# A change to a kernel

A Trainium2 kernel in Tile. Each change is traced through the code before it is run; then its result is given, and at the end why.

## The inputs

From the reference program:

~~~python
D_MODEL = 1024
BATCH = 1
SEQ = 1024
DEPTH = 1
MIX_WIDTH = D_MODEL
PLE_DIM = 256
DA_WIDTH = MIX_WIDTH // 2
DA_HEADS = 4
DA_V_DIM = DA_WIDTH // DA_HEADS
DA_HEAD_DIM = DA_V_DIM // 2
ROT_DIM = DA_HEAD_DIM // 4
ROPE_THETA = 500000.0
Q_BLOCK = 128
HG_WIDTH = MIX_WIDTH - DA_WIDTH
HG_HEADS = 4
HG_KEY_DIM = HG_WIDTH // HG_HEADS
HG_VAL_DIM = HG_WIDTH // HG_HEADS
CHUNK = 64
D_FF = 2816
CONV_WIDTH = 3
EPS = 1e-6
IN_SPLIT_SIZES = (
    DA_HEADS * 2 * DA_HEAD_DIM,
    DA_HEADS * 2 * DA_HEAD_DIM,
    DA_HEADS * DA_V_DIM,
    HG_HEADS * HG_KEY_DIM,
    HG_HEADS * HG_KEY_DIM,
    HG_HEADS * HG_KEY_DIM,
    HG_HEADS * HG_VAL_DIM,
    HG_HEADS * HG_VAL_DIM,
)
IN_COLS = sum(IN_SPLIT_SIZES)
IN_SPLIT_POINTS = tuple(int(c) for c in np.cumsum(IN_SPLIT_SIZES)[:-1])
HEAD_DIM = 64
CONV_HEADS = 4
ATTN_HEADS = 8
SGU_HEADS = 4
CONV_W = CONV_HEADS * HEAD_DIM
ATTN_W = ATTN_HEADS * HEAD_DIM
SGU_W = SGU_HEADS * HEAD_DIM
D_MIX = CONV_W + ATTN_W + SGU_W
def setup_inputs(seed=0):
    out = dict(first_inputs(seed))
    for name, value in second_inputs(seed + 1).items():
        if name != "x":
            out[name + "_2"] = value
    return out
def setup_inputs(seed=0):
    import zlib
    import numpy as np
    out = dict(_drawn_inputs(seed))
    spreads = {}
    factors = {'lam_q1': 64.0,
     'hg_lb_gamma': 3.104,
     'ffn_conv_b': 5.149,
     'norm_ple_g': 6.537,
     'q_norm_g_2': 5.144,
     'k_norm_g_2': 7.132,
     'sgu_norm_g_2': 6.376,
     'sgu_b_2': 4.696,
     'norm3_g_2': 36.358}
    for name, (base, spread) in spreads.items():
        noise = np.random.default_rng([zlib.crc32(name.encode()), seed]).standard_normal(out[name].shape)
        drawn = base * np.exp(spread * noise) if base else spread * noise
        out[name] = jnp.asarray(drawn.astype(out[name].dtype))
    for name, factor in factors.items():
        out[name] = (out[name] * factor).astype(out[name].dtype)
    return out
~~~

## The kernel

This version passes the check below. Parts that the changes do not touch are left out, as marked.

~~~python
from contextlib import ExitStack
import numpy as np
import concourse.bass as bass
from concourse import mybir
F32 = mybir.dt.float32
F32R = mybir.dt.float32r
I32 = mybir.dt.int32
U8 = mybir.dt.uint8
AF = mybir.ActivationFunctionType
ALU = mybir.AluOpType
AX = mybir.AxisListType
PSUM = bass.MemoryType.PSUM
# ... lines 13 to 15 left out
D = 1024
KD = 8
# ... lines 18 to 24 left out
LAT = dict(stack=0, da_head=0, da_t=724, da_step=3405, da_end=0, hg_load=2324, hg_q=2358, hg_gate=12790,
# ... lines 26 to 30 left out
A_BASE = dict(q=0, k=4, v=8, hq=12, hm=16, hn=20, vh=24, hg=28)
A_ORDER = [(k[:-1], int(k[-1])) for k in (
    "q0 k0 hq0 v0 q1 k1 hg0 v2 q3 q2 hq1 hg1 k2 vh0 hn0 k3 "
    "vh2 hm0 hm1 hg2 hq3 hm2 hq2 hn1 hn2 hm3 hg3 hn3").split()]
B_BASE = dict(b=0, c=2, h=4, q=6, k=10, s=14, u=18, w=20)
B_ORDER = [(k[:-1], int(k[-1])) for k in (
    "q0 k0 u0 s2 q1 w0 u1 s0 b1 h0 k1 b0 c0 k2 c1 q2 "
    "h1 k3 q3").split()]
COLS = {}
# ... lines 40 to 48 left out
def weight_order():
# ... lines 50 to 64 left out
    parts = []
    for n in FF_PARTS:
        parts.append(list(range(k, k + n)))
# ... lines 68 to 70 left out
    for j, n in enumerate(FF_PARTS):
# ... lines 72 to 75 left out
    for j in range(len(parts)):
        upto = parts[j][-1] + 1
        if j + 1 < len(parts):
            upto += 1
        while emitted < upto:
# ... lines 81 to 122 left out
class Kern:
    def __init__(self, tc, aps, dbg=None, upto=None):
# ... lines 125 to 134 left out
        self.halt = next(i for i, e in enumerate(self.seq) if e[0] == "w_ff2")
# ... lines 136 to 144 left out
    def U(self, name, dt=F32):
        return self.upool.tile([P, S], dt, tag="u", name=name)
    def col(self, name, i=0):
        o, _ = COLS[name]
        return self.cols[:, o + i:o + i + 1]
    def _w_dma(self, pool=None):
        mat, b, _ = self.seq[self.ndma]
# ... lines 152 to 155 left out
    def _w_slots(self):
        out, c = [], 0
        for i, (_, _, n) in enumerate(self.seq):
# ... lines 159 to 163 left out
    def _w_split(self, using):
# ... lines 165 to 168 left out
        raw = self.raws.pop(i)
        nc.scalar.activation(out=self.WH[:, s], in_=raw, func=AF.Copy)
        eng = nc.vector if i % 8 == 7 or i < 3 or self.fast else nc.gpsimd
        eng.tensor_tensor(out=self.WL[:, s], in0=raw, in1=self.WH[:, s].bitcast(F32), op=ALU.subtract)
        self.nsplit += 1
        return True
    def w_use(self, mat, b, n=1, ahead=2):
# ... lines 176 to 179 left out
        while ahead and self.ndma <= min(self.nsplit + 1, last):
            self._w_dma()
        for j in range(i, min(i + n + ahead, last + 1)):
            if j < i + n:
                using.add(self.ring[j])
            elif j == i + n + BRK and not (n == 1 and self.seq[j - 1][2] == 2):
                break
            if self.nsplit == j:
                while self.ndma <= j:
# ... lines 189 to 193 left out
    def run_hooks(self, now=False):
        if self.hooks and (now or not self.ordered):
            self.hooks.pop(0)()
            self.log("h")
    def strip(self, s, off, KT, xH, xL, evac, alloc=None, wide=None):
        nc = self.nc
        both = wide() if wide else None
        for h in range(2):
            hs = slice(h * 512, (h + 1) * 512)
            ps = both[:, hs] if wide else (alloc or self.ps_d)()
# ... lines 204 to 217 left out
            if not wide:
                evac(h, ps)
            elif h:
                evac(0, both[:, 0:512])
                evac(1, ps)
            yield 1300
    def token_pair(self, s, xH, xL, evac):
        nc = self.nc
        for t in range(8):
            ps = self.ps_d()[:, 0:256]
            ts = slice(t * P, (t + 1) * P)
            i = 0
            for k in range(KD):
# ... lines 231 to 241 left out
            evac(t, ps)
            yield 24 * 109
    def ps_d(self):
# ... lines 245 to 250 left out
    def merge_in(self, order, *chains):
        chains = dict(zip("012", map(iter, chains)))
        def piece(c):
# ... lines 254 to 257 left out
            r = next(chains[c], None) if c in chains else WAIT
# ... lines 259 to 266 left out
        while chains:
# ... lines 268 to 270 left out
    def merge(self, dense, *aux):
# ... lines 272 to 275 left out
        while more or live:
            ran = False
            for e in live:
                if e[0] <= now:
                    r = next(e[1], None)
                    if r != WAIT:
                        self.log("12"[list(aux).index(e[1])])
                    if r is None:
                        live.remove(e)
                    elif r == WAIT:
# ... lines 286 to 293 left out
            r = next(dense, None) if more and hold <= now else WAIT
# ... lines 295 to 298 left out
            elif isinstance(r, tuple):
                hold = now + r[1]
            elif r != WAIT:
# ... lines 302 to 306 left out
    W_CLASS = dict(P1="11", P2="21", P3="22", P4="T4", P5="T1", P6="T2", P7="T3")
    def wino_begin(self, units, lead):
# ... lines 309 to 315 left out
        for i, (u, k) in enumerate(order):
# ... lines 317 to 321 left out
        self.wq = dict(units=units, order=order, sts=[{} for _ in units], n=0, slot=lambda i: (first + i) % 8, loads=loads, lead=lead)
    def wino_ready(self, upto):
        q = self.wq
        def load(upto):
            while q["loads"] and q["loads"][0][0] <= upto:
                _, u, key = q["loads"].pop(0)
                mat, b = q["units"][u]
                t = self.U("raw_b") if key == "b" else self.rawpool.tile([P, 1024], F32, tag="raw", name="raw_a")
                self.nc.sync.dma_start(out=t, in_=self.aps[mat][b + (key == "b")])
                q["sts"][u][key] = t
                t = None
# ... lines 333 to 361 stand in the diff
        elif k == "P4":
            src = b[:, hi]
        else:
            src = st["s3"][:, hi]
        WH, WL = (w.rearrange("p r (h c) -> p (r h) c", h=2)[:, slot] for w in (self.WH, self.WL))
        nc.scalar.activation(out=WH, in_=src, func=AF.Copy)
        eng = nc.gpsimd if k in ("P1", "P2") and not self.fast else nc.vector
        eng.tensor_tensor(out=WL, in0=src, in1=WH.bitcast(F32), op=ALU.subtract)
        if k == "P5":
            st["s"] = st["a"] = None
        elif k == "P4":
# ... lines 373 to 379 stand in the diff
        n = len(order)
        WH, WL = (w.rearrange("p r (h c) -> p (r h) c", h=2) for w in (self.WH, self.WL))
        ps = {}
        last = len(q["units"]) - 1
        for i, (u, k) in enumerate(order):
            self.wino_ready(i)
            slot = q["slot"](i)
            own = {"P1": "a", "P6": "a", "P7": "a", "P4": "a", "P2": "b", "P5": "d", "P3": "d"}[k]
            fresh = k in ("P1", "P2", "P5")
            if fresh:
                ps[u, own] = banks[own]()
            bank = ps[u, own]
            cls = X[self.W_CLASS[k]]
            for j in range(4):
                wh, wl = WH[:, slot, j * P:(j + 1) * P], WL[:, slot, j * P:(j + 1) * P]
                h, l = cls[j][:, 0:512], cls[j][:, 512:1024]
                for e, (x, y) in enumerate(((wh, h), (wl, h), (wh, l))):
                    nc.tensor.matmul(bank, x, y, start=(fresh and j == 0 and e == 0), stop=(j == 3 and e == 2), skip_group_check=True)
            cls = h = l = None
            if u == last:
                X.pop(self.W_CLASS[k])
            evac(u, k, bank)
            if k in ("P2", "P4", "P3"):
# ... lines 403 to 411 stand in the diff
    def rstd_a(self, a, y, u):
        nc = self.nc
        nc.scalar.activation(out=y, in_=a, func=AF.Ln)
        nc.scalar.activation(out=y, in_=y, func=AF.Exp, scale=-0.5)
        nc.scalar.activation(out=u, in_=y, func=AF.Square, scale=0.5 ** 0.5)
    def rstd_b(self, a, y, u):
        nc = self.nc
        nc.vector.scalar_tensor_tensor(out=u, in0=u, scalar=-1.0, in1=a, op0=ALU.mult, op1=ALU.mult)
        nc.vector.scalar_tensor_tensor(out=y, in0=u, scalar=1.5, in1=y, op0=ALU.add, op1=ALU.mult)
    def set_ln(self):
        if self.aset != "ln":
# ... lines 423 to 428 left out
    def sum_steps(self, sq, width, out, ones, gap, apply=None):
        nc = self.nc
        halves = [slice(h * 512, (h + 1) * 512) for h in range(2)]
        self.set_ln()
        ps = self.ps_n()
        for hs in halves:
            nc.tensor.matmul(ps[:, hs], ones, sq[:, hs], start=True, stop=True)
        a, y, u = sq, out, self.U("rs_u")
        for hs in halves:
            nc.vector.tensor_scalar(out=a[:, hs], in0=ps[:, hs], scalar1=1.0 / width, scalar2=EPS, op0=ALU.mult, op1=ALU.add)
            self.rstd_a(a[:, hs], y[:, hs], u[:, hs])
        yield 1716, gap
        for hs in halves:
            self.rstd_b(a[:, hs], y[:, hs], u[:, hs])
            if apply is not None:
                apply(hs)
    def head_norm(self, x, width, ones, apply):
# ... lines 446 to 448 left out
        R = self.U("hn_R")
        yield from self.sum_steps(sq, width, R, ones, LAT["n_r"], lambda hs: apply(R, hs))
        yield 0, 0
    def hook_steps(self, steps):
        def go():
            if next(steps, None) is not None:
                self.hooks.append(go)
        self.hooks.append(go)
    def norm_tile(self, st, m, xm, gname):
        late = self.norm_parts(st, m, xm, gname)
        if "late" in st:
            st.pop("late")()
        st["late"] = late
        self.norm_square(st, m, xm)
        if m == KD - 1:
            st.pop("late")()
    def norm_parts(self, st, m, xm, gname):
        nc = self.nc
        g = self.col(gname, m)
        H = self.U(f"xH{m}", F32R)
        L = self.U(f"xL{m}", F32R)
        nc.scalar.activation(out=H, in_=xm, func=AF.Copy, scale=g)
        st["H"].append(H)
# ... lines 472 to 478 stand in the diff
            nc.scalar.activation(out=st["acc"], in_=xm, func=AF.Square)
        else:
            sq = self.U("sq")
# ... lines 482 to 488 stand in the diff
        nc = self.nc
        lo, hi = slice(0, 512), slice(512, 1024)
        X, late = st["X"], st["late"]
        i = m // 2
        nc.sync.dma_start(out=spill, in_=xm)
        t = self.U("xg")
        nc.scalar.activation(out=t, in_=xm, func=AF.Copy, scale=self.col(gname, m))
        def high(cls, src):
            c = self.U("x" + cls, F32R)
            nc.scalar.activation(out=c[:, lo], in_=src, func=AF.Copy)
            X.setdefault(cls, []).append(c)
# ... lines 500 to 517 stand in the diff
        w = dict(e=st.pop("even"), t=t)
        def t2():
# ... lines 520 to 548 stand in the diff
        nc.scalar.activation(out=H, in_=x, func=AF.Copy)
        (eng or nc.vector).tensor_tensor(out=L, in0=x, in1=H.bitcast(F32), op=ALU.subtract)
        return H, L
    def build(self):
        tc, nc = self.tc, self.nc
        with ExitStack() as ctx:
            pool = lambda name, bufs, **kw: ctx.enter_context(tc.tile_pool(name=name, bufs=bufs, **kw))
            cst = pool("cst", 1)
            self.rawpool = pool("raw", 2)
            ring = pool("ring", 1)
            self.upool = pool("u", 41)
            self.spool = pool("s", 1)
# ... lines 561 to 585 left out
    def consts(self):
# ... lines 587 to 597 left out
        nc.vector.tensor_reduce(out=sm, in_=pr, axis=AX.X, op=ALU.add)
# ... lines 599 to 601 left out
        nc.vector.tensor_tensor(out=self.nlam, in0=sm[:, 1:2], in1=sm[:, 0:1], op=ALU.subtract)
# ... lines 603 to 605 left out
        o, _ = COLS["gamma"]
# ... lines 607 to 610 left out
        for l in range(2):
            nc.vector.tensor_tensor(out=e[:, :, l], in0=gm[:, :, l], in1=mx, op=ALU.subtract)
# ... lines 613 to 651 left out
    def scale_tables(self):
        nc = self.nc
        nc.gpsimd.tensor_tensor(out=self.SR, in0=self.SR, in1=self.R, op=ALU.mult)
        nc.gpsimd.tensor_tensor(out=self.CR, in0=self.CR, in1=self.R, op=ALU.mult)
    def r_columns(self):
        nc = self.nc
        ps = self.ps_n()
        for t in range(8):
            ts = slice(t * P, (t + 1) * P)
            nc.tensor.transpose(ps[:, ts], self.R[:, ts], self.ident)
        nc.vector.tensor_copy(out=self.Rc, in_=ps.rearrange("p (t c) -> p t c", t=8)[:, :, 0])
        self.done.add("Rc")
    def block1_mix(self):
# ... lines 665 to 668 left out
        with tc.tile_pool(name="psA", bufs=1, space=PSUM) as psA:
            self.ps_o = self.ps_t = lambda: psA.tile([P, 512], F32, tag="t", name="ps_t", bufs=2)
            self.ps_s = self.ps_n = lambda: psA.tile([P, 1024], F32, tag="s", name="ps_s", bufs=2)
            self.ones = self.cst.tile([P, P], F32, name="ones")
            nc.vector.memset(self.ones, 1.0)
            self.one_col = self.ones[:, 0:1]
            self.Rc = self.cst.tile([P, 8], F32, name="Rc")
            ps = self.ps_t()[:, 0:P]
            for i in range(16):
                nc.tensor.matmul(ps, self.ones, self.ones, start=True, stop=True)
            ps = None
            self.set_ln()
            st = dict(H=[], L=[])
            xt = []
            for m in range(KD):
# ... lines 684 to 693 left out
            self.st = dict(H=[], L=[])
# ... lines 695 to 700 left out
    def dense_mix(self, st, xt):
        nc = self.nc
        for m in range(KD):
# ... lines 704 to 706 left out
            if m > 1:
                self.norm_square(st, m - 2, xt[m - 2], nc.vector)
        for m in range(KD - 2, KD):
            self.norm_square(st, m, xt[m], nc.vector)
# ... lines 711 to 716 left out
    def dense_in(self, st):
        nc = self.nc
        xH, xL = st.pop("H"), st.pop("L")
# ... lines 720 to 724 left out
        def rope(key):
            raw = self.raw_qk[key]
            while not rots:
                yield 0, 0
            rot = rots.pop(0)
# ... lines 730 to 737 left out
            self.done.add(key)
        def qk_evac(key):
            raw = self.raw_qk[key] = self.U("raw_" + key)
            def evac(h, ps):
                nc.scalar.copy(out=raw[:, h * 512:(h + 1) * 512], in_=ps)
                if h:
                    self.hook_steps(rope(key))
            return evac
        def qk(c, key):
            return self.strip(self.w_use("w_in", c), 0, KD, xH, xL, qk_evac(key))
        def first(cs, keys):
            ss = self.first_slots
            wide = self.ps_s()
            ps = [[wide[:, 0:512], wide[:, 512:1024]], [self.ps_d(), self.ps_d()]]
            for k in range(KD):
                for s_, p in zip(ss, ps):
                    wh, wl = self.WH[:, s_, k * P:(k + 1) * P], self.WL[:, s_, k * P:(k + 1) * P]
                    for h in range(2):
                        hs = slice(h * 512, (h + 1) * 512)
                        for i, (a, b) in enumerate(((wh, xH[k]), (wl, xH[k]), (wh, xL[k]))):
                            nc.tensor.matmul(p[h], a, b[:, hs], start=(k == 0 and i == 0), stop=(k == KD - 1 and i == 2))
            mine, self.hooks = self.hooks, [self.r_columns, self.rope_tables, self.scale_tables, self.consts]
            for key, p in reversed(list(zip(keys, ps))):
                ev = qk_evac(key)
# ... lines 762 to 769 left out
        def v_da(j):
            def evac(t, ps):
                nc.scalar.activation(out=self.vda[t][:, j * 256:(j + 1) * 256], in_=ps, func=AF.Copy, scale=self.Rc[:, t:t + 1])
            while "Rc" not in self.done:
                yield WAIT
            yield from self.token_pair(self.w_use("w_in", 8 + 2 * j, 2), xH, xL, evac)
# ... lines 776 to 778 left out
        def v_hg(j):
            dst = []
            def evac(t, ps):
# ... lines 782 to 786 left out
            while "Rc" not in self.done:
                yield WAIT
            yield from self.token_pair(self.w_use("w_in", 24 + 2 * j, 2), xH, xL, evac)
        def hg(c, i):
            box = []
            def evac(h, ps):
# ... lines 793 to 795 left out
                nc.vector.tensor_tensor(out=box[0][:, hs], in0=ps, in1=self.R[:, hs], op=ALU.mult)
                if h:
                    nc.sync.dma_start(out=self.scr_hg[i], in_=box[0])
            return self.strip(self.w_use("w_in", c), 0, KD, xH, xL, evac)
# ... lines 800 to 802 left out
        for n, (kind, i) in enumerate(A_ORDER[2:]):
# ... lines 804 to 812 left out
            if kind == "vh":
                yield from v_hg(i // 2)
                key, full = "hv", 2
            else:
                yield from hg(c, 4 * i + ("hq", "hm", "hn", "hg").index(kind))
                key, full = f"hg{i}", 4
            count[key] = count.get(key, 0) + 1
            if count[key] == full:
                self.done.add(key)
    def stack(self, src, scale, roles, out):
        nc = self.nc
        lo = self.U("stk_lo", F32R) if roles == "stationary" else None
        for m in range(2):
            a, b = slice(64 * m, 64 * m + 64), slice(64 - 64 * m, 128 - 64 * m)
            H = self.U(f"stk{m}", F32R)
            nc.scalar.activation(out=H[a], in_=src[a], func=AF.Copy, scale=scale)
            L = lo if lo is not None else self.U(f"stkl{m}", F32R)
            nc.vector.scalar_tensor_tensor(
                out=L[a], in0=src[a], scalar=scale, in1=H[a].bitcast(F32), op0=ALU.mult, op1=ALU.subtract)
            nc.gpsimd.dma_start(out=H[b], in_=L[a] if lo is not None else H[a])
            if lo is not None:
# ... lines 834 to 838 left out
    def diff_attention(self):
# ... lines 840 to 842 left out
        def finish(h, o_raw):
            def apply(R, hs):
                nc.vector.scalar_tensor_tensor(out=o_raw[:, hs], in0=o_raw[:, hs], scalar=self.g08, in1=R[:, hs], op0=ALU.mult, op1=ALU.mult)
# ... lines 846 to 848 left out
            return self.head_norm(o_raw, P, self.ones, apply)
# ... lines 850 to 869 left out
        def back(n):
            while len(pend) > n:
                pd = pend.pop(0)
# ... lines 873 to 880 left out
        for h in range(4):
            while not {f"q{h}", f"k{h}", "consts"} <= self.done:
                yield WAIT
            A, B = [], []
            yield from self.stack(self.raw_qk.pop(f"q{h}"), 0.125, "stationary", A)
            yield from back(1)
            yield from self.stack(self.raw_qk.pop(f"k{h}"), 1.0, "moving", B)
# ... lines 888 to 891 left out
            for i in range(8):
                while "vda" not in self.done:
                    yield WAIT
                pd = pend.pop(0) if len(pend) == 2 else None
# ... lines 896 to 902 left out
                for m in range(2):
                    sc = self.ps_s()
                    for hf in range(2):
                        hs = slice(hf * 512, (hf + 1) * 512)
                        nc.tensor.matmul(sc[:, hs], A[m][:, qs], B[m][0][:, hs], start=True, stop=False)
                        nc.tensor.matmul(sc[:, hs], A[m][:, qs], B[m][1][:, hs], start=False, stop=True)
                    nc.vector.tensor_reduce(out=nm[:, m:m + 1], in_=sc, axis=AX.X, op=ALU.max, negate=True)
# ... lines 910 to 926 left out
                if ended is not None:
                    if i > 0 and next(ended, None) is None:
# ... lines 929 to 931 left out
        A = B = None
# ... lines 933 to 939 left out
    def hgrn(self):
        nc = self.nc
        while "da_s" not in self.done or "hv" not in self.done:
# ... lines 943 to 955 left out
        def gather(K, Q, m):
            out = []
            for X, left, right in ((K, "N", "M"), (Q, "M", "N")):
                x = self.U("gather")
                xv = x.rearrange("p (b two m) -> p b two m", two=2, m=m)
                for side, d in enumerate((left, right)):
                    v = X[d].rearrange("p (b two m) -> p b two m", two=2, m=m)[:, :, side]
# ... lines 963 to 965 left out
        def fin(h, o_raw, sg):
            parts = []
            def apply(R, hs):
                nc.vector.tensor_tensor(out=o_raw[:, hs], in0=o_raw[:, hs], in1=R[:, hs], op=ALU.mult)
                if h > 1:
                    if not parts:
                        parts.extend((self.U(f"oh{h}H", F32R), self.U(f"oh{h}L", F32R)))
                    H, L = parts
                    nc.scalar.activation(out=H[:, hs], in_=o_raw[:, hs], func=AF.Copy)
                    nc.vector.tensor_tensor(out=L[:, hs], in0=o_raw[:, hs], in1=H[:, hs].bitcast(F32), op=ALU.subtract)
                if hs.start:
                    self.dbg(f"o_hg{h}", [o_raw])
                    self.oT[4 + h] = tuple(parts) or o_raw
                    self.done.add(f"ohg{h}")
            steps = self.head_norm(o_raw, P, self.ones, apply)
            yield next(steps)
# ... lines 982 to 998 left out
        tail = loaded = ahead = None
        for h in range(4):
# ... lines 1001 to 1038 left out
            for li, m in enumerate(LEVELS):
# ... lines 1040 to 1052 left out
                if tail is not None and li > 0 and next(tail, None) is None:
                    tail = None
# ... lines 1055 to 1109 left out
            tail = fin(h, o_raw, sg)
# ... lines 1111 to 1113 left out
    def add_x(self, m):
        def evac(h, ps):
# ... lines 1116 to 1118 left out
    def dense_out(self):
        nc = self.nc
        self.x = []
        def load_x():
            m = len(self.x)
            if m < KD:
                self.x.append(self.U(f"xr{m}"))
                nc.sync.dma_start(out=self.x[m], in_=self.aps["xT"][m])
        while "da" not in self.done:
            yield WAIT
        for h in range(4):
            t = self.U("oda")
            nc.sync.dma_start(out=t, in_=self.scr_oda[h])
            self.oT[h] = self.split(t, f"od{h}", eng=nc.gpsimd if h % 2 else nc.vector)
        t = None
        load_x()
        load_x()
        yield 0, LAT["out"]
        blk = 0
        for j, ks in enumerate(([0, 1, 2, 3], [4, 5], [6, 7])):
            if j:
                while f"ohg{2 * j - 1}" not in self.done:
                    yield WAIT
                split = False
                for k in ks:
                    if not isinstance(self.oT[k], tuple):
                        self.oT[k] = self.split(self.oT[k], f"oh{k}", eng=nc.gpsimd if k % 2 else nc.vector)
                        split = True
                if j < 2 and split:
                    yield 0, LAT["out_hg"]
            n = len(ks)
            for b in range(n):
                s = self.w_use("w_out", blk)
                blk += 1
                for i in range(8 // n):
                    m = 8 // n * b + i
                    yield from self.strip(s, i * n * P, n, [self.oT[k][0] for k in ks], [self.oT[k][1] for k in ks], self.add_x(m))
                    load_x()
                    if j == 2:
                        self.norm_tile(self.st, m, self.x[m], "ffn_g")
            for k in ks:
                self.oT.pop(k)
    def ffn1(self):
        tc, nc = self.tc, self.nc
        with tc.tile_pool(name="psF", bufs=1, space=PSUM) as psF:
            self.ps_n = lambda: psF.tile([P, 1024], F32, tag="n", name="ps_n")
            al = lambda: psF.tile([P, 512], F32, tag="f", name="ps_f", bufs=4)
            self.merge(self.dense_ffn1(al))
        self.dbg("x_ffn", self.x)
    def dense_ffn1(self, al):
# ... lines 1169 to 1171 left out
        def gate_up(m):
            a = self.U("a")
            ge = self.U("ge")
            def evac_a(h, ps):
                nc.vector.tensor_tensor(out=a[:, h * 512:(h + 1) * 512], in0=ps, in1=self.R[:, h * 512:(h + 1) * 512], op=ALU.mult)
                if h:
# ... lines 1178 to 1182 left out
                    nc.gpsimd.tensor_tensor(out=ge, in0=ge, in1=self.R, op=ALU.mult)
            def evac_u(h, ps):
                hs = slice(h * 512, (h + 1) * 512)
                nc.vector.tensor_tensor(out=ge[:, hs], in0=ps, in1=ge[:, hs], op=ALU.mult)
                if h:
                    f[m] = self.split(ge, f"f{m}")
            yield from self.strip(self.w_use("w_gate", m), 0, KD, xH, xL, evac_a, al)
            yield from self.strip(self.w_use("w_up", m), 0, KD, xH, xL, evac_u, al)
        nst = dict(H=[], L=[])
        emitted, k0, blk = 0, 0, 0
        for j, n in enumerate(FF_PARTS):
            last = j == len(FF_PARTS) - 1
            upto = k0 + n + (0 if last else 1)
            while emitted < upto:
# ... lines 1197 to 1204 left out
            for b in range(n):
                s = self.w_use("w_down", blk)
                blk += 1
                for i in range(per):
                    m = b * per + i
                    yield from self.strip(s, i * n * P, n, hs, ls, self.add_x(m))
                    if last:
                        self.norm_tile(nst, m, self.x[m], "ple_g")
            for k in range(k0, k0 + n):
                f.pop(k)
            k0 += n
        self.st = nst
    def load_p(self, name):
        ps = []
        for k in range(2):
            t = self.U("pT")
            self.nc.sync.dma_start(out=t, in_=self.aps[name][k])
            ps.append(self.split(t, f"p{k}", eng=self.nc.gpsimd))
        return [a for a, _ in ps], [b for _, b in ps]
    def gate_strip(self, mat, m, al):
        nc = self.nc
        gt = self.U(f"gate{m}")
        def evac(h, ps):
            hs = slice(h * 512, (h + 1) * 512)
            nc.vector.tensor_tensor(out=gt[:, hs], in0=ps, in1=self.R[:, hs], op=ALU.mult)
            if h:
                self.act(AF.Sigmoid, out=gt, in_=gt)
        return gt, self.strip(self.w_use(mat, m), 0, KD, self.st["H"], self.st["L"], evac, al)
    def ple_strip(self, s, off, m, gt, pH, pL, after, alloc=None, wide=None, halves=False):
        nc = self.nc
        def evac(h, ps):
# ... lines 1236 to 1240 left out
            elif h:
                nc.vector.tensor_tensor(out=self.x[m], in0=self.x[m], in1=gt, op=ALU.add)
                after(m)
        return self.strip(s, off, 2, pH, pL, evac, alloc, wide)
    def ple1_mix2(self):
        tc, nc = self.tc, self.nc
        self.scr_x = self.dram.tile([KD + 1, P, 1024], F32, name="scr_x")
        self.scr_y = self.dram.tile([7, P, 1024], F32, name="scr_y")
        self.scr_f = self.dram.tile([NFF2 + KD, P, 1024], F32, name="scr_f")
# ... lines 1250 to 1262 left out
    def dense_ple1(self):
        nc = self.nc
        pH, pL = self.load_p("pT")
        self.acc = [self.U("acc0"), self.U("acc1")]
        self.more_ps = self.ps_t
        xH, xL = [], []
        first = [[self.ps_d, self.ps_d], [self.ps_t, self.ps_t]]
        late = []
        def after(m):
# ... lines 1272 to 1275 left out
            else:
                split(m)
                while late:
                    late.pop()()
                late.append(squares(m, x))
        def squares(m, x):
            sqs = []
            for j in range(2):
                sc = self.col("fin_g", m) if j else 1.0
                sqs.append(self.U("sq") if m else self.acc[j])
                nc.scalar.activation(out=sqs[j], in_=x, func=AF.Square, scale=sc)
            def add():
                for j in range(2 if m else 0):
                    eng = nc.gpsimd if m in (4, 5, 6) or (j and m < KD - 1) else nc.vector
                    eng.tensor_tensor(out=self.acc[j], in0=self.acc[j], in1=sqs[j], op=ALU.add)
            return add
        def split(m):
            g = self.fg1[:, m:m + 1]
            H, L = self.U(f"xH{m}", F32R), self.U(f"xL{m}", F32R)
            nc.scalar.activation(out=H, in_=self.x[m], func=AF.Copy, scale=g)
            nc.vector.scalar_tensor_tensor(out=L, in0=self.x[m], scalar=g, in1=H.bitcast(F32), op0=ALU.mult, op1=ALU.subtract)
            xH.append(H)
            xL.append(L)
            self.x[m] = None
        def ahead(k):
            for s_, p in zip(ss, first):
                wh, wl = self.WH[:, s_, k * P:(k + 1) * P], self.WL[:, s_, k * P:(k + 1) * P]
                for h in range(2):
# ... lines 1304 to 1306 left out
                    for i, (a, b) in enumerate(((wh, xH[k]), (wl, xH[k]), (wh, xL[k]))):
                        nc.tensor.matmul(p[h], a, b[:, hs], start=(k == 0 and i == 0), stop=(k == KD - 1 and i == 2))
        def early():
            split(0)
            split(1)
            while self.ndma <= self.nsplit:
# ... lines 1313 to 1316 left out
        for b in range(2):
            for m in range(5 * b, 5 + 3 * b):
                gt, g = self.gate_strip("w_pgate", m, None)
                if m == KD - 1:
# ... lines 1321 to 1325 left out
            if b:
                self.st = None
                self.more_ps = None
                assert all(k not in "sw" for k, _ in B_ORDER[:2])
# ... lines 1330 to 1332 left out
                split(2)
                split(3)
            for j in range(4):
                yield from self.ple_strip(s, j * 256, 4 * b + j, gts.pop(0), pH, pL, after, wide=self.ps_s)
                if b:
                    ahead(j)
        late.pop()()
        for k in range(4, KD):
# ... lines 1341 to 1347 left out
    def norm_R2(self):
        nc = self.nc
        self.R = self.U("R2")
# ... lines 1351 to 1355 left out
        a0, a1 = self.acc
        self.acc = None
        for hs in halves:
            nc.tensor.matmul(ps[:, hs], self.ones, a1[:, hs], start=True, stop=False)
            nc.tensor.matmul(ps[:, hs], eps, a0[:, hs], start=False, stop=True)
        y, u = self.R, self.U("rs_u")
        for hs in halves:
            nc.vector.tensor_scalar(out=a1[:, hs], in0=ps[:, hs], scalar1=1.0 / D, scalar2=EPS * EPS, op0=ALU.mult, op1=ALU.add)
# ... lines 1364 to 1366 left out
        def first_only():
            R1 = self.U("R1")
            yield from self.sum_steps(a0, D, R1, self.ones, 0)
            nc.sync.dma_start(out=self.scr_x[KD], in_=R1)
# ... lines 1371 to 1373 left out
    def dense_in2(self):
# ... lines 1375 to 1387 left out
        def scaled(key, after):
            t = self.U("p_" + key)
            def evac(h, ps):
                hs = slice(h * 512, (h + 1) * 512)
                nc.vector.tensor_tensor(out=t[:, hs], in0=ps, in1=self.R[:, hs], op=ALU.mult)
                if h:
                    after(t)
            return evac
# ... lines 1396 to 1404 left out
        def c_v():
            cv.extend(self.U(f"cv{i}") for i in range(2))
            def evac(t, ps):
# ... lines 1408 to 1410 left out
            while "Rc" not in self.done:
                yield WAIT
            yield from self.token_pair(self.w_use("w_in2", 20, 2), xH, xL, evac)
            self.hooks.append(cv_norm)
        vsb = []
        def v_sb(j):
# ... lines 1417 to 1419 left out
            def evac(t, ps):
# ... lines 1421 to 1424 left out
            while "Rc" not in self.done:
                yield WAIT
            yield from self.token_pair(self.w_use("w_in2", 14 + 2 * j, 2), xH, xL, evac)
            self.done.add(f"vsb{j}")
        def cv_norm():
            cs = self.U("cvs")
            ss, y, t = (cs[:, 32 * i:32 * (i + 1)].rearrange("p (t g) -> p t g", t=8) for i in range(3))
            for i in range(2):
                sq = self.U("sq")
                nc.gpsimd.tensor_tensor(out=sq, in0=cv[i], in1=cv[i], op=ALU.mult)
                nc.vector.tensor_reduce(out=ss[:, 4 * i:4 * i + 4], in_=sq.rearrange("p (t g e) -> p t g e", t=4, g=4), axis=AX.X, op=ALU.add)
# ... lines 1436 to 1449 left out
        def sgu_try():
            for j in sorted(cu):
# ... lines 1452 to 1464 left out
        def sgu(j):
# ... lines 1466 to 1473 left out
            nc.gpsimd.tensor_tensor(out=y, in0=y, in1=cu.pop(j), op=ALU.mult)
# ... lines 1475 to 1477 left out
        def head_qk(key, gname):
            def after(t):
                def apply(R, hs):
                    nc.vector.scalar_tensor_tensor(out=t[:, hs], in0=t[:, hs], scalar=self.col(gname), in1=R[:, hs], op0=ALU.mult, op1=ALU.mult)
                    if hs.start:
                        self.raw_qk[key] = t
                        self.done.add(key)
                self.hook_steps(self.head_norm(t, 64, self.bd, apply))
            return scaled(key, after)
# ... lines 1487 to 1493 left out
        def conv(j):
            ac, ah, ab = (cin.pop((k, j)) for k in "chb")
# ... lines 1496 to 1518 left out
        for kind, i in B_ORDER[2:]:
            if kind == "w":
                yield from c_v()
            elif kind == "s":
                yield from v_sb(i // 2)
            else:
                yield from self.strip(self.w_use("w_in2", B_BASE[kind] + i), 0, KD, xH, xL, evac_of(kind, i), wide=wide)
# ... lines 1526 to 1529 left out
    def dense_out2(self):
        nc = self.nc
        y = {}
        for j in range(4):
            while f"y{j}" not in self.done:
# ... lines 1535 to 1537 left out
            y[j] = self.split(t, f"y{j}", eng=nc.gpsimd if j % 2 else nc.vector)
        while "R1" not in self.done:
            yield WAIT
        R1 = self.U("R1")
        nc.sync.dma_start(out=R1, in_=self.scr_x[KD])
        self.x = []
        def load_x():
            m = len(self.x)
            if m < KD:
                self.x.append(self.U(f"xr{m}"))
                nc.sync.dma_start(out=self.x[m], in_=self.scr_x[m])
                nc.vector.scalar_tensor_tensor(out=self.x[m], in0=self.x[m], scalar=self.col("fin_g", m), in1=R1, op0=ALU.mult, op1=ALU.mult)
        load_x()
        load_x()
        yield 0, LAT["out2"]
        for b in range(4):
            s = self.w_use("w_out2", b)
            for j in range(2):
                yield from self.strip(s, j * 512, 4, [y[k][0] for k in range(4)], [y[k][1] for k in range(4)], self.add_x(2 * b + j))
# ... lines 1557 to 1563 stand in the diff
                while f"yb{k}" not in self.done:
                    yield WAIT
                t = self.U("yld")
                nc.sync.dma_start(out=t, in_=self.scr_y[4 + k])
                self.yT[k] = self.split(t, f"yb{k}", eng=nc.gpsimd)
            while f"yb{2 * part + 1}" not in self.done:
                yield WAIT
            if part:
                self.vsb = t = None
            for b in range(2):
                s = self.w_use("w_out2", 4 + 2 * part + b)
# ... lines 1575 to 1577 left out
                for j in range(4):
                    m = 4 * b + j
                    yield from self.strip(s, j * 256, 2, [self.yT[k][0] for k in ks], [self.yT[k][1] for k in ks], self.add_x(m))
                    if part == 1:
                        self.wino_tile(nst, m, self.x[m], "n2_g", self.scr_f[NFF2 + m])
# ... lines 1583 to 1585 left out
            for k in ks:
                self.yT.pop(k)
        self.st = nst
    def stick_breaking(self):
# ... lines 1590 to 1606 left out
        def product():
# ... lines 1608 to 1616 left out
            if i == 7:
                self.dbg(f"y_b{p}", [yb])
                if p == 3:
                    self.yT[p] = self.split(yb, f"yb{p}")
# ... lines 1621 to 1624 left out
        def drain(left):
            while len(queue) > left or len(turned) > 1:
                if len(turned) > 1:
                    yield product(), 0
                else:
                    u = queue.pop(0)
# ... lines 1631 to 1633 left out
        for p in range(4):
            while f"q{p}" not in self.done or f"k{p}" not in self.done:
                yield WAIT
            A, B = [], []
            yield from self.stack(self.raw_qk.pop(f"q{p}"), 0.125, "stationary", A)
            yield from drain(2)
            yield from self.stack(self.raw_qk.pop(f"k{p}"), 1.0, "moving", B)
            yield from drain(0)
            yield 0, LAT["sb_head"]
            while "vsb0" not in self.done or "vsb1" not in self.done:
                yield WAIT
            yb = self.U("yb")
            for i in range(8):
                n = 8 - i
                w = n * P
                for a in range(2):
                    pd = queue.pop(0) if len(queue) > SB_LAG else None
# ... lines 1651 to 1653 left out
                    for c0 in range(0, w, 512):
                        cn = min(512, w - c0)
                        for part in range(2):
                            nc.tensor.matmul(z[:, c0:c0 + cn], A[a][:, i * P:(i + 1) * P], B[a][part][:, i * P + c0:i * P + c0 + cn],
# ... lines 1658 to 1665 left out
                    queue.append(dict(p=p, i=i, n=n, W=beta, y=yb))
# ... lines 1667 to 1672 left out
                    yield 0, LAT["sb"] + LAT["sb_w"] * w / 1024
        A = B = None
        yield 0, LAT["sb"]
        yield from drain(0)
    def ffn2(self):
        tc, nc = self.tc, self.nc
        with tc.tile_pool(name="psH", bufs=1, space=PSUM) as psH:
            self.ps_n = lambda: psH.tile([P, 1024], F32, tag="n", name="ps_n")
            al = lambda: psH.tile([P, 512], F32, tag="f", name="ps_f", bufs=4)
            self.ff1(al)
            self.merge(self.dense_ff2())
        self.dbg("x_ffn2", self.x)
# ... lines 1685 to 1692 stand in the diff
        self.x = []
        def evac(u, k, ps):
            R = lambda hs: self.R[:, hs]
            e = live.setdefault(u, {})
            if k == "P1":
                e["y0"] = self.U("fr")
                nc.scalar.copy(out=e["y0"][:, lo], in_=ps)
            elif k == "P2":
                nc.vector.tensor_tensor(out=e["y0"][:, lo], in0=ps, in1=e["y0"][:, lo], op=ALU.add)
            elif k == "P6":
                e["u"] = self.U("u23")
                nc.scalar.copy(out=e["u"][:, lo], in_=ps)
            elif k == "P5":
                e["d"] = ps
            elif k == "P7":
                nc.scalar.copy(out=e["u"][:, hi], in_=ps)
                e["y1"] = self.U("fr")
                nc.vector.tensor_tensor(out=e["y1"][:, hi], in0=e.pop("d"), in1=e["u"][:, hi], op=ALU.add)
            elif k == "P4":
                nc.vector.scalar_tensor_tensor(out=e["y1"][:, lo], in0=ps, scalar=0.0, in1=R(lo), op0=ALU.max, op1=ALU.mult)
                nc.vector.scalar_tensor_tensor(out=e["y1"][:, hi], in0=e["y1"][:, hi], scalar=0.0, in1=R(hi), op0=ALU.max, op1=ALU.mult)
                done(2 * u + 1, e.pop("y1"))
            else:
                nc.vector.tensor_tensor(out=e["y0"][:, hi], in0=ps, in1=e.pop("u")[:, lo], op=ALU.add)
                nc.vector.scalar_tensor_tensor(out=e["y0"], in0=e["y0"], scalar=0.0, in1=self.R, op0=ALU.max, op1=ALU.mult)
                done(2 * u, e.pop("y0"))
        def done(m, y):
# ... lines 1720 to 1743 stand in the diff
            self.x.append(self.U(f"xr{m}"))
# ... lines 1745 to 1757 stand in the diff
            for b in range(4):
                s = self.w_use("w_ff2", 4 * j + b)
                self.ff_load(4 * j + 4 + b)
                for i in range(2):
                    m = 2 * b + i
                    self.load_x()
                    yield from self.strip(s, i * 512, 4, [f[k][0] for k in ks], [f[k][1] for k in ks], self.add_x(m))
                    if last:
                        self.norm_tile(nst, m, self.x[m], "n3_g")
                if b and not last:
                    parts(4 * j + 3 + b)
            if not last:
                parts(4 * j + 7)
            for k in ks:
                f.pop(k)
        self.st = nst
    def ple2(self):
        tc, nc = self.tc, self.nc
        with tc.tile_pool(name="psI", bufs=1, space=PSUM) as psI:
            self.ps_n = lambda: psI.tile([P, 1024], F32, tag="n", name="ps_n")
            al = lambda: psI.tile([P, 512], F32, tag="f", name="ps_f", bufs=4)
            self.merge(self.dense_ple2(al))
    def dense_ple2(self, al):
# ... lines 1781 to 1783 left out
        for b in range(2):
            gts = []
            for m in range(4 * b, 4 * b + 4):
                gt, g = self.gate_strip("w_pgate2", m, al)
# ... lines 1788 to 1790 left out
            for j, gt in enumerate(gts):
                yield from self.ple_strip(s, j * 256, 4 * b + j, gt, pH, pL, out, al, halves=4 * b + j == KD - 1)
# ... lines 1793 to 1798 left out
def _parts(w, parts):
    out, k = [], 0
    for n in parts:
        a = w[k * P:(k + n) * P].reshape(n, P, KD, P).transpose(2, 1, 0, 3)
# ... lines 1803 to 1806 left out
def _constants():
    ident = np.eye(P, dtype=np.float32)
    sign = np.ones((P, 1), np.float32)
# ... lines 1810 to 1817 left out
    for m in LEVELS:
        same = (s // (2 * m)) == (t // (2 * m))
        left, right = (s // m) % 2 == 0, (t // m) % 2 == 1
        masks.append(same & (left == right))
# ... lines 1822 to 1864 left out
def kernel(**inputs):
# ... lines 1866 to 1871 left out
    aps["yT"] = nc.dram_tensor("yT", (KD, P, S), F32, kind="ExternalOutput").ap()
# ... lines 1873 to 1876 left out
    y = np.asarray(r.results[0]["yT"]).reshape(D, S)
    return np.ascontiguousarray(y.T[::-1])[None]
~~~

## The check

Each version is built for the chip and then run in the instruction-level simulator with its race detector on. The run must end, and the outputs must be finite and agree with the reference within bounds. A version can fail by a data race, a semaphore race, a deadlock, NaN or inf, wrong values, a read of memory that it has not written, or a refusal by the build. The simulator fills memory that was never written with NaN and refuses most reads of bytes that still belong to an earlier tile. Tile gives a tile its slot at its first write; tiles of one tag take their slots in the order in which the code first writes them, while other ready work may be reordered; a deadlock over slots is found when the kernel is built. The race detector takes semaphore waits and drains, with what follows from them, as order. Queue order serves between TensorE's matmuls and transposes, except in the row-tile case below; on another engine it does not order a compute instruction's write after an earlier compute instruction's read, whatever the distance. It also counts as data races, when nothing orders them, two engines on one PSUM bank and 32-partition quadrant, reads included; two matmuls from different row tiles of one tiling mode into one bank and quadrant; and two Pool instructions in which different Q7 cores both read or both write the same 16 partitions, the cores being counted from each operand's start partition. A wait on an engine's compute instruction covers its earlier compute instructions. Most reads of SBUF or PSUM bytes last written under another tensor's name are refused, padding included.

## Change 1, to the kernel above

~~~diff
--- before.py
+++ after.py
@@ -333,29 +333,29 @@
         while q["n"] <= min(upto, len(q["order"]) - 1):
             u, k = q["order"][q["n"]]
             load(q["n"])
-            self.wino_prepare(q["sts"][u], q["slot"](q["n"]), k)
+            self.wino_prepare(q["sts"][u], q["slot"](q["n"]), k, self.nc.vector if u < 2 else self.nc.gpsimd)
             if k == "P2" and u < q["lead"]:
                 q["sts"][u]["a"] = None
             load(q["n"] + 3)
             q["n"] += 1
-    def wino_prepare(self, st, slot, k):
+    def wino_prepare(self, st, slot, k, eng):
         nc = self.nc
         lo, hi = slice(0, 512), slice(512, 1024)
         a, b = st.get("a"), st.get("b")
-        pool_sub = lambda out, x, y, op: nc.gpsimd.tensor_tensor(out=out, in0=x, in1=y, op=op)
+        diff = lambda out, x, y, op: eng.tensor_tensor(out=out, in0=x, in1=y, op=op)
         if k == "P1":
             src = a[:, lo]
         elif k == "P2":
             src = a[:, hi]
         elif k == "P6":
             st["s"] = s = self.U("S12")
-            pool_sub(s[:, lo], b[:, lo], b[:, hi], ALU.add)
-            pool_sub(s[:, hi], s[:, lo], a[:, lo], ALU.subtract)
+            diff(s[:, lo], b[:, lo], b[:, hi], ALU.add)
+            diff(s[:, hi], s[:, lo], a[:, lo], ALU.subtract)
             src = s[:, hi]
         elif k == "P5":
             st["s3"] = s = self.U("S34")
-            pool_sub(s[:, lo], a[:, lo], b[:, lo], ALU.subtract)
-            pool_sub(s[:, hi], a[:, hi], st["s"][:, hi], ALU.subtract)
+            diff(s[:, lo], a[:, lo], b[:, lo], ALU.subtract)
+            diff(s[:, hi], a[:, hi], st["s"][:, hi], ALU.subtract)
             src = st["s"][:, lo]
         elif k == "P7":
             src = st["s3"][:, lo]
@@ -373,7 +373,7 @@
             st["b"] = None
         elif k == "P3":
             st["s3"] = None
-    def wino(self, X, banks, evac, late, tail=None):
+    def wino(self, X, banks, evac, step, tail=None):
         nc = self.nc
         q = self.wq
         order = q["order"]
@@ -403,9 +403,7 @@
                 ps.pop((u, own))
             bank = None
             self.run_hooks()
-            for _ in range(2):
-                if late:
-                    late.pop(0)()
+            step(i)
             self.wino_ready(i + 7)
             if tail is not None:
                 tail(n - 1 - i)
@@ -472,7 +470,7 @@
         st["L"].append(L)
         return lambda: nc.vector.scalar_tensor_tensor(
             out=L, in0=xm, scalar=g, in1=H.bitcast(F32), op0=ALU.mult, op1=ALU.subtract)
-    def norm_square(self, st, m, xm, eng=None):
+    def norm_square(self, st, m, xm, eng=None, hook=True):
         nc = self.nc
         if m == 0:
             st["acc"] = self.U("acc")
@@ -482,7 +480,7 @@
             nc.scalar.activation(out=sq, in_=xm, func=AF.Square)
             eng = eng or (nc.vector if m == KD - 1 else nc.gpsimd)
             eng.tensor_tensor(out=st["acc"], in0=st["acc"], in1=sq, op=ALU.add)
-        if m == KD - 1:
+        if m == KD - 1 and hook:
             self.R = None
             self.hooks.append(lambda: self.norm_R(st))
     def wino_tile(self, st, m, xm, gname, spill):
@@ -500,18 +498,15 @@
         def low(cls, src):
             c = X[cls][i]
             nc.vector.tensor_tensor(out=c[:, hi], in0=src, in1=c[:, lo].bitcast(F32), op=ALU.subtract)
-        def parts(cls, src):
-            high(cls, src)
-            low(cls, src)
         sub = lambda out, x, y: nc.vector.tensor_tensor(out=out, in0=x, in1=y, op=ALU.subtract)
-        if "low" in st:
-            st.pop("low")()
+        if m % 2 and m > 1:
+            self.wino_step(st)
+        while len(st["low"]) > m % 2:
+            st["low"].pop(0)()
         cls = "21" if m % 2 else "11"
         high(cls, t[:, lo])
-        st["low"] = lambda: low(cls, t[:, lo])
-        self.norm_square(st, m, xm)
-        if m == KD - 1:
-            st.pop("low")()
+        st["low"].append(lambda: low(cls, t[:, lo]))
+        self.norm_square(st, m, xm, hook=False)
         if m % 2 == 0:
             st["even"] = t
             return
@@ -520,29 +515,47 @@
             w["A"] = self.U("tA")
             sub(w["A"][:, lo], w["e"][:, hi], w["e"][:, lo])
             sub(w["A"][:, hi], w["t"][:, hi], w["A"][:, lo])
-            parts("T2", w["A"][:, hi])
+            high("T2", w["A"][:, hi])
         def t1():
-            parts("T1", w["A"][:, lo])
+            high("T1", w["A"][:, lo])
             w["B"] = self.U("tB")
             sub(w["B"][:, hi], w["t"][:, lo], w["A"][:, hi])
+        def t1_low():
+            low("T1", w["A"][:, lo])
             w["A"] = None
         def t3():
             sub(w["B"][:, lo], w["t"][:, hi], w["e"][:, hi])
             w["e"] = None
-            parts("T3", w["B"][:, lo])
-        def t4():
-            parts("T4", w["B"][:, hi])
+            high("T3", w["B"][:, lo])
+        def t4_low():
+            low("T4", w["B"][:, hi])
             w["B"] = None
-        def t22():
-            parts("22", w["t"][:, hi])
+        def t22_low():
+            low("22", w["t"][:, hi])
             w["t"] = None
-        for c, f in enumerate((t2, t1, t3, t4, t22)):
+        for c, f in enumerate((
+                (t2, lambda: low("T2", w["A"][:, hi])), (t1, t1_low), (t3, lambda: low("T3", w["B"][:, lo])),
+                (lambda: high("T4", w["B"][:, hi]), t4_low), (lambda: high("22", w["t"][:, hi]), t22_low))):
             late.append((c, i, f))
+    def wino_step(self, st):
+        late = st["late"]
+        f = None
+        if late:
+            f = min(late, key=lambda e: e[:2])
+            late.remove(f)
+            f[2][0]()
+        while st["low"]:
+            st["low"].pop(0)()
+        if f:
+            st["low"].append(f[2][1])
     def norm_R(self, st):
         R = self.U("R")
         for _ in self.sum_steps(st.pop("acc"), D, R, self.ones, 0):
             pass
         self.R = R
+    def norm_steps(self, st):
+        R = self.R = self.U("R")
+        yield from self.sum_steps(st.pop("acc"), D, R, self.ones, 0)
     def split(self, x, name, scale=None, eng=None):
         nc = self.nc
         H, L = self.U(name + "H", F32R), self.U(name + "L", F32R)
@@ -1557,7 +1570,7 @@
                 load_x()
         R1 = None
         y.clear()
-        nst = dict(X={}, late=[])
+        nst = dict(X={}, late=[], low=[])
         for part in range(2):
             ks = [2 * part, 2 * part + 1]
             for k in ks[:2 - part]:
@@ -1685,8 +1698,15 @@
     def ff1(self, al):
         nc = self.nc
         X = self.st["X"]
-        late = [f for _, _, f in sorted(self.st["late"], key=lambda e: e[:2])]
+        st = self.st
         self.st = None
+        norm = self.norm_steps(st)
+        def step(i):
+            for _ in range(2):
+                if st["late"] or st["low"]:
+                    self.wino_step(st)
+            if i in (6, 8):
+                next(norm, None)
         lo, hi = slice(0, 512), slice(512, 1024)
         live = {}
         self.fl = []
@@ -1720,24 +1740,30 @@
             nc.scalar.activation(out=y, in_=y, func=AF.Square)
             nc.sync.dma_start(out=self.scr_f[m], in_=y)
         def tail(left):
-            if left == 5:
+            if left == 8:
                 self.halt = len(self.seq)
                 self._w_dma()
                 self._w_dma()
-            if left == 3:
-                self.ff_load(0)
-                self.ff_load(1)
+            if left == 7:
+                for k in range(4):
+                    self.ff_load(k)
+                self.load_x()
+            if left in (3, 2):
+                for k in range(2):
+                    self.ff_part(2 * (3 - left) + k)
+                self.load_x()
             if left == 1:
                 self._w_split(set())
-                self.ff_load(2)
-                self.ff_load(3)
-                self.load_x()
-        self.wino(X, dict(a=al, b=self.ps_d, d=self.ps_d), evac, late, tail)
+        self.f = {}
+        self.wino(X, dict(a=al, b=self.ps_d, d=self.ps_d), evac, step, tail)
     def ff_load(self, k):
         if k == len(self.fl) and k < NFF2:
             t = self.U("fl")
             self.nc.sync.dma_start(out=t, in_=self.scr_f[k])
             self.fl.append(t)
+    def ff_part(self, k):
+        self.f[k] = self.split(self.fl[k], f"f{k}", eng=self.nc.gpsimd if k % 4 == 3 and k > 3 else self.nc.vector)
+        self.fl[k] = None
     def load_x(self):
         m = len(self.x)
         if m < KD:
@@ -1745,13 +1771,8 @@
             self.nc.sync.dma_start(out=self.x[m], in_=self.scr_f[NFF2 + m])
     def dense_ff2(self):
         nc = self.nc
-        f = {}
-        def parts(k):
-            f[k] = self.split(self.fl[k], f"f{k}", eng=nc.gpsimd if k % 4 == 3 else nc.vector)
-            self.fl[k] = None
+        f, parts = self.f, self.ff_part
         nst = dict(H=[], L=[])
-        for k in range(4):
-            parts(k)
         for j in range(8):
             last = j == 7
             ks = range(4 * j, 4 * j + 4)
~~~

### Trace

1. The hunks in order.
   - `wino_ready`/`wino_prepare`: the S12/S34 differences go to `nc.vector` for units 0 and 1, else `nc.gpsimd`.
   - `wino`: the `late` pops become `step(i)`.
   - `norm_square`: a `hook` flag that can suppress the R hook and `self.R = None`.
   - `wino_tile`: the `low` half (hi columns of each class tile) goes through a list `st["low"]`, and each late entry becomes a pair (high, low). `wino_step` runs one pair's high and the pending lows.
   - `norm_steps`: the R computation becomes a generator, driven at i = 6 and 8.
   - `dense_out2`: `low=[]` is added.
   - `ff1`: `step`; a tail with earlier `_w_dma`, `ff_load`, `load_x` and splits; `self.f`, `ff_part`.
   - `dense_ff2`: it uses `self.f` and drops its first four splits.

2. Engine change. `diff(s[:, hi], s[:, lo], a[:, lo], ALU.subtract)` has two SBUF inputs starting at partition 0, so the quadrant hang the Trainium skill describes for VectorE cannot arise. The dependence of the second op on the first is tracked by Tile's access history. The operands are legal on both engines and no PSUM is involved.

3. `wino_tile` by hand.
   - m=0: low=[11.0].
   - m=1: length 1 is not above 1; 21.0 is appended; pair 0 enters `late`.
   - m=2: both are flushed; low=[11.1].
   - m=3: `wino_step` picks (0,0): T2.0 high, 11.1 flushed, T2.0 low queued; then 21.1 is queued.
   - m=6: everything is flushed; low=[11.3].
   - m=7: T2.2 high, 11.3 flushed; low=[T2.2, 21.3].

   The old `if m == KD - 1: st.pop("low")()` is gone, so 21.3's hi half is unwritten when `ff1` starts. Is it read too soon? Iteration 0 must be P1: P2's evacuation needs `e["y0"]` from P1, P5's preparation needs `st["s"]` from P6, and P6 and the rest need a bank that P1 or P5 opened. P1 reads class 11, which is complete. `step(0)` runs before iteration 1 and its first `wino_step` flushes both entries. This closes for class 21.

4. The later classes. Three late entries were taken in `wino_tile`, leaving 17, two per step.
   - i=0: (0,3),(1,0). i=2: (1,3),(2,0). i=4: (2,3),(3,0). i=6: (3,3),(4,0). i=8: (4,3), and its second call flushes the last low.
   - Complete with lows: T2 after 0, T1 after 2, T3 after 4, T4 after 6, 22 after 8.
   - Before, with 20 entries at two per step, these were 1, 3, 5, 7 and 9.

   Every class is complete one iteration sooner, so whatever the left-out order is, no matmul that read written columns now reads unwritten ones.

5. Lifetimes inside `w`. T2's low reads `w["A"]` and is flushed by the next even tile or the next `wino_step`, long before (1,i) and `t1_low`, which sets A to None. `t1` writes B's hi half before `t1_low` runs. `t3` writes B's lo half and clears e after T2's use. T3's low runs one step later, ahead of `t4_low`. `t22_low` clears t last. `min` on `e[:2]` never compares functions, and `w` and `i` are fresh per call. Nothing is read after it is dropped.

6. R. `self.R` is assigned at i=6 with only `rstd_a` applied, and `rstd_b` refines it at i=8, after that iteration's evacuation. Can an evacuation read the half-made R? Only P4 and P3 use it. Their earliest index is bounded by the passing version: T4 was completed after i=7, so P4 had index at least 8. Index 8 itself would read the unrefined R. The `order` lines are left out. Within a unit P4 follows P1, P2, P6, P5 and P7. Two leading (P1,P2) pairs followed by whole units put P4 at 7, which the old code forbids. Three put it at 9, four at 11, and two units interleaved at 10 or beyond. Each natural order reads R after step 8. This remains a residual uncertainty, not a fault seen.

7. The statistic itself. `acc` is complete after m=7. `ps_n` is psH's own two-bank tile, set before `ff1`; its matmuls use `start=True, stop=True`, away from banks a, b and d. `sum_steps` yields once, so the second `next` finishes it and releases acc and rs_u. The name `self.R` stays on the old R a little longer, until i=6.

8. Slots of tag "u" (41), assuming three leading units and counting live tiles.
   - After `step(6)`: X 25, xg 4, acc/R/rs_u 3, three `fr`, one `u23`, one raw_b, one S34, making 38.
   - `wino_ready(13)` may add raw_b of unit 2, making 39.
   - i=7: each 22 high adds one before its predecessor's low frees an xg, so the peak is 40. P4's preparation then drops one, to 38.
   - i=8: y1 makes 39 and the last high 40; then two xg go, and the norm's end frees two more.

   Four leading units trade `u23` for a `y0` and have less in preparation. The peak stays at 40. The margin is one slot, and the left-out loads could shift it.

9. The end of `dense_out2`, m=7: X 11, xg 8, tA 3, acc, sq, one xr and four yT give 29. There is room even with preloaded raw_b.

10. Tail at left=8: i=n-9. `wino_ready(n-2)` has already run, and its `load` reaches past the end, so every raw_a is issued. The last unit's P5 (index n-4, in the plain order) was prepared at i=n-11, which sets `st["a"] = None`. Both slots of the two-slot raw pool are therefore freed by earlier instructions when the two `_w_dma` calls write. `_w_split` still comes at left=1, as in the old text, with the same ring slots.

11. Tail at left=7: `ff_load(0..3)` satisfy `k == len(self.fl)` in turn. They read `scr_f[0..3]`, which `done` wrote for units 0 and 1 far earlier in program order. `load_x` reads `scr_f[NFF2]`, spilled in `wino_tile`. Slots: X 20, R, fl 4, xr 1, making 26, besides the tiles still live from evacuation. At left=8 and 7 the last unit frees four class tiles each while evacuation adds at most one.

12. Tail at left=3 and 2: parts 0,1 then 2,3, that is `2 * (3 - left) + k`, plus load_x of 1 and 2. By then 16 or more class tiles are gone. In `dense_ff2`, `ff_load(4)` meets `len(self.fl) == 4`, and `parts(4)` onward writes the same dictionary `self.f` that the strips read. Each strip appends at most one x and `add_x(m)` finds m loaded. `k > 3` sends only part 3 to VectorE; both engines may write SBUF.

13. Weighing. Every class write precedes its reads by at least the old margin, the DRAM reads follow their writes, and Tile supplies the waits. The riskiest new access is the read of `self.R` by P4's evacuation against the `rstd_b` at i=8; the old completion point of T4, with the natural orders of step 6, puts that read later. Next is the slot pool at 40 of 41. The forecast is a pass, with a late-R wrong value or a slot deadlock as the remaining risks.

Verdict before the run: it passes the check (chance of passing: 80 in 100).

### Result

The version passed the check. It also gave the right result on a Trainium2 chip.

## Why change 1 passed

A near version read memory that it had not written, or went out of bounds:

~~~text
RuntimeError: Attempt to read data for sbuf tensor xT2_15234 (id: 1164) accessed memory that's potentially conflicting with
  - y1L_13779 (line 146, 
~~~

From that version to this one:

~~~diff
--- before.py
+++ after.py
@@ -502,12 +502,10 @@
         if m % 2 and m > 1:
             self.wino_step(st)
-        elif "low" in st:
-            st.pop("low")()
+        while len(st["low"]) > m % 2:
+            st["low"].pop(0)()
         cls = "21" if m % 2 else "11"
         high(cls, t[:, lo])
-        st["low"] = lambda: low(cls, t[:, lo])
+        st["low"].append(lambda: low(cls, t[:, lo]))
         self.norm_square(st, m, xm, hook=False)
-        if m == KD - 1:
-            st.pop("low")()
         if m % 2 == 0:
             st["even"] = t
@@ -547,8 +545,8 @@
             late.remove(f)
             f[2][0]()
-        if "low" in st:
-            st.pop("low")()
+        while st["low"]:
+            st["low"].pop(0)()
         if f:
-            st["low"] = f[2][1]
+            st["low"].append(f[2][1])
     def norm_R(self, st):
         R = self.U("R")
@@ -1573,5 +1571,5 @@
         R1 = None
         y.clear()
-        nst = dict(X={}, late=[])
+        nst = dict(X={}, late=[], low=[])
         for part in range(2):
             ks = [2 * part, 2 * part + 1]
@@ -1706,5 +1704,5 @@
         def step(i):
             for _ in range(2):
-                if st["late"] or "low" in st:
+                if st["late"] or st["low"]:
                     self.wino_step(st)
             if i in (6, 8):
~~~

The easiest place to break is the deferred subtraction that fills the upper 512 columns of each class tile. At every odd m above 1 two are pending at once: `wino_step` leaves a T2 low, and class 21's low follows.

`st["low"].append(lambda: low(cls, t[:, lo]))` keeps both, and `while len(st["low"]) > m % 2` leaves the T2 entry alone at odd m. The next even tile flushes both; after m = 7, the first `wino_step` in `step(0)` does, and T2's fourth low follows in the second call.

The near version held one entry. At m = 3, 5 and 7 `st["low"] = f[2][1]` stored T2's low, and `st["low"] = lambda: low(cls, t[:, lo])` overwrote it uncalled. Three of four T2 tiles thus never got their upper halves, which P6 reads as `cls[j][:, 512:1024]`. The message names `xT2_15234`, in bytes of the earlier tile `y1L_13779`; the likely reader is a P6 matmul. The deciding rule, from the code, is that each queued low must be called before its columns are read; the message and check say that stale bytes are refused.

The trace in hindsight. The forecast was right. Step 3 decided it: "T2.0 low queued; then 21.1 is queued" is exactly what the near version lost, and step 4's schedule recounts correctly: 17 entries left, T2 complete after 0, 22 after 8.

One sentence of step 13 is false: "Every class write precedes its reads by at least the old margin". Class 21's fourth low, which the old code ran at m = 7, now runs in `step(0)`, so its margin shrank; step 3 shows why it still comes before iteration 1. 

Steps 6, 8 and 10 rested on the left-out `order` and loads, and step 3's opening P1 was inferred. The pass settles the doubts about a wrong value from a half-refined `self.R`, within the bounds of the check, and about slots of tag "u" for this program; it does not show which R each evacuation read, and the exact peak of 40 is not run. The right result on the chip settles no more than that run.

To carry over. When a change defers the write of half a tile through a stored closure, run the loop by hand to see whether a second store can come before the first is called. Then check that every queued write is called before the matmul that reads those columns.
